# A change to a kernel

A Trainium2 kernel in Tile. Each change is traced through the code before it is run; then its result is given, and at the end why.

## The inputs

From the reference program:

~~~python
D_MODEL = 1024
BATCH = 1
SEQ = 512
DEPTH = 1
PLE_DIM = 256
DN_HEADS = 4
DN_HEAD_DIM = 128
DN_WIDTH = DN_HEADS * DN_HEAD_DIM
CONV_WIDTH = 4
CHUNK = 64
DA_HEADS = 4
DA_HEAD_DIM = 64
DA_V_DIM = 2 * DA_HEAD_DIM
DA_QK_WIDTH = DA_HEADS * 2 * DA_HEAD_DIM
DA_WIDTH = DA_HEADS * DA_V_DIM
Q_BLOCK = 128
N_GROUPS = 4
EXPERTS_PER_GROUP = 4
N_EXPERTS = N_GROUPS * EXPERTS_PER_GROUP
TOP_K_IN_GROUP = 2
EXPERT_FF = 256
IN_SIZES = (3 * DN_WIDTH, DN_WIDTH, DN_HEADS, DN_HEADS, DA_QK_WIDTH, DA_QK_WIDTH, DA_WIDTH, 2 * D_MODEL)
IN_DIM = sum(IN_SIZES)
LN_EPS = 1e-5
RMS_EPS = 1e-6
kernel_name = 'hybrid_deltanet_diffattn_hmoe_deepnorm'
_first_inputs = setup_inputs
_narrow_inputs = setup_inputs
~~~

The reference program's inputs, by name, type and shape:

~~~text
x: float32 [1, 512, 1024]
p: float32 [1, 1, 512, 256]
emb_ln_g: float32 [1024]
emb_ln_b: float32 [1024]
w_in: float32 [1, 1024, 5640]
b_in: float32 [1, 5640]
conv_w: float32 [1, 4, 1536]
dn_a_log: float32 [1, 4]
dn_dt_bias: float32 [1, 4]
dn_norm_w: float32 [1, 128]
w_dn_o: float32 [1, 512, 1024]
da_lq1: float32 [1, 64]
da_lk1: float32 [1, 64]
da_lq2: float32 [1, 64]
da_lk2: float32 [1, 64]
da_subln_w: float32 [1, 128]
w_da_o: float32 [1, 512, 1024]
w_out: float32 [1, 1024, 1024]
ln1_g: float32 [1, 1024]
ln1_b: float32 [1, 1024]
w_router_group: float32 [1, 1024, 4]
b_router_group: float32 [1, 4]
w_router_expert: float32 [1, 1024, 16]
b_router_expert: float32 [1, 16]
w_exp_gate: float32 [1, 16, 1024, 256]
w_exp_up: float32 [1, 16, 1024, 256]
w_exp_down: float32 [1, 16, 256, 1024]
w_ple_gate: float32 [1, 1024, 1024]
b_ple_gate: float32 [1, 1024]
w_ple_proj: float32 [1, 256, 1024]
ln2_g: float32 [1, 1024]
ln2_b: float32 [1, 1024]
~~~

## The kernel

This version passes the check below. Parts that the changes do not touch are left out, as marked.

~~~python
import math
from contextlib import ExitStack, contextmanager
import concourse.bass as bass
import concourse.tile as tile
from concourse import mybir
from concourse._compat import with_exitstack
F32 = mybir.dt.float32
F32R = mybir.dt.float32r
BF16 = mybir.dt.bfloat16
I32 = mybir.dt.int32
AF = mybir.ActivationFunctionType
OP = mybir.AluOpType
AX = mybir.AxisListType
PSUM = bass.MemoryType.PSUM
DRAM = bass.MemoryType.DRAM
S = 512
D = 1024
NT = 4
NE = 16
ALPHA = 2.0 ** 0.25
LN_EPS = 1e-5
RMS_EPS = 1e-6
LAM_INIT = 0.8 - 0.6 * math.exp(-0.3 * 0)
BIG = 1e30
PGW = (262, 262, 262, 258)
PW = 504
C_EMBG, C_EMBB, C_BIN, C_CONV, C_DNW, C_SUB = 0, 8, 16, 56, 104, 105
NCOL = 106
R_ALOG, R_DT, R_LQ, R_LK = 0, 4, 8, 136
R_BB, R_BPG = 264, 784
R_EG, R_EB, R_G1, R_B1, R_G2, R_B2 = 1828, 2852, 3876, 4900, 5924, 6948
NROW = 7972
K_ID, K_U, K_ONE, K_CAP, K_M1, K_M2, K_IOTA, K_PID = 0, 128, 256, 384, 512, 576, 640, 768
K_DESC = 773
K_DIST = 780
NCST = 780 + 512
NKEEP = 780
NB, NM, NM2, NX, NY = 19, 13, 7, 3, 2
LOADS, SPLITS, PGL, AHEAD, PRE, LSLOPE, LMIN = 7, 2, 8, 3, 4, 0.5, 3
def steps(gen):
    for _ in gen:
        pass
def weave(main, side, per):
    n = 0
    live = True
    for _ in main:
        n += 1
        if live and n % per == 0:
            live = next(side, None) is not None
    for _ in side:
        pass
@with_exitstack
def block_kernel(ctx, tc, x, pT, wA, wB, wO, wM, wPG, wPP, wE, wD, cols, rows, consts, out):
    nc = tc.nc
    PE, DVE, ACT, POOL = nc.tensor, nc.vector, nc.scalar, nc.gpsimd
    cp = ctx.enter_context(tc.tile_pool(name="cp", bufs=1))
    bp = ctx.enter_context(tc.tile_pool(name="bp", bufs=NB))
    sp = ctx.enter_context(tc.tile_pool(name="sp", bufs=3))
    mps = ExitStack()
    mp = mps.enter_context(tc.tile_pool(name="mp", bufs=NM))
    pg = ctx.enter_context(tc.tile_pool(name="pg", bufs=3, space=PSUM))
    pt = ctx.enter_context(tc.tile_pool(name="pt", bufs=5, space=PSUM))
    dp = ctx.enter_context(tc.tile_pool(name="dp", bufs=1, space=DRAM))
    n_tiles = [0]
    mids = [mp]
    def nm(base):
        n_tiles[0] += 1
        return f"{base}_{n_tiles[0]}"
    def big(shape, dt=F32, name="big"):
        return bp.tile([128] + list(shape), dt, name=nm(name), tag="B")
    def mid(shape, dt=F32, name="mid"):
        return mids[-1].tile([128] + list(shape), dt, name=nm(name), tag="M")
    def small(w, dt=F32, name="small"):
        return cp.tile([128, w], dt, name=nm(name))
    def tiny(w, name, dt=F32):
        return sp.tile([128, w], dt, name=name, tag="tiny4")
    def bank(name="ps"):
        return pt.tile([128, 512], F32, name=nm(name), tag="T")
    def gbank(name="pg"):
        return pg.tile([128, 512], F32, name=nm(name), tag="G")
    def h4(ap):
        return ap.rearrange("p (h d) -> p h d", h=4)
    def bc(ap2, n):
        return ap2.rearrange("p (h o) -> p h o", o=1).to_broadcast([128, 4, n])
    def row_ap(off, n):
        return bass.AP(tensor=rows.tensor, offset=rows.offset + off, ap=[[0, 128], [1, n]])
    @contextmanager
    def strict(*engines):
        traced = nc.cur_bb.bb.instructions
        n0 = len(traced)
        yield
        for eng in engines:
            mine = [i for i in traced[n0:] if i.engine == eng.engine]
            for a_, b_ in zip(mine, mine[1:]):
                tc.add_manual_dep(b_, a_.name, mybir.DependencyInfo(mybir.DependencyClass.NoSync, mybir.DependencyReason.DATA),
                                  reason="program order")
    def behind(eng):
        return tc.issue_after(next(i for i in reversed(nc.cur_bb.bb.instructions) if i.engine == eng.engine))
    cst = cp.tile([128, NKEEP], F32, name="cst")
    emb = big([2, 1024], name="emb")
    xt = [big([2, 1024], name="x") for _ in range(2)]
    ptile = big([2, 512], name="ptile")
    def load_x(t):
        nc.sync.dma_start(xt[t // 2][:, t % 2, :], x[t * 128:(t + 1) * 128, :])
    load_x(0)
    nc.sync.dma_start(cst[:, 0:K_CAP], consts[:, 0:K_CAP])
    nc.sync.dma_start(ptile, pT)
    col = cp.tile([128, NCOL], F32, name="col")
    ident = cst[:, K_ID:K_ID + 128]
    upper = cst[:, K_U:K_U + 128]
    ones = cst[:, K_ONE:K_ONE + 128]
    cap = cst[:, K_CAP:K_CAP + 128]
    iota = cst[:, K_IOTA:K_IOTA + 128]
    pid = cst[:, K_PID:K_PID + 4]
    dummy = cst[:, K_PID + 4:K_PID + 5]
    desc = cst[:, K_DESC:K_DESC + 4]
    half = cp.tile([128, 32], F32, name="half")
    POOL.memset(half[:, :16], -0.5)
    POOL.memset(half[:, 16:], 0.5)
    junk = cp.tile([128, 128], F32, name="junk")
    def pool_pow(out_ap, in_ap, n, neg=True):
        e = half[:, 0:n] if neg else half[:, 16:16 + n]
        POOL.tensor_tensor(out_ap, in_ap, e, op=OP.pow)
    stream = [("PP", 0, wPP, [2, 1024])]
    for c in range(2):
        stream.append(("B", c, wB[c], [8, 260]))
    for c in range(12):
        stream.append(("A", c, wA[c], [8, 256]))
    for a in range(2):
        for j in range(2):
            stream.append(("A", 12 + 4 * a + 2 * j, wA[12 + 4 * a + 2 * j], [8, 256]))
            stream.append(("A", 13 + 4 * a + 2 * j, wA[13 + 4 * a + 2 * j], [8, 256]))
            stream.append(("O", (a, j), wO[a, j], [4, 512]))
    for c in range(4):
        stream.append(("M", c, wM[c], [4, 512]))
    for c in range(3):
        stream.append(("PG", c, wPG[c], [8, 262]))
    for e in range(NE):
        stream.append(("E", (e, 0), wE[e, 0], [4, 512]))
        stream.append(("E", (e, 1), wE[e, 1], [4, 512]))
        if e:
            stream.append(("D", e - 1, wD[e - 1], [2, 1024]))
        if e == 4 - PRE:
            stream.append(("PG", 3, wPG[3], [8, 262]))
    stream.append(("D", NE - 1, wD[NE - 1], [2, 1024]))
    where = {(k, i): n for n, (k, i, _, _) in enumerate(stream)}
    raw, parts = {}, {}
    nload, nsplit = [0], [0]
    def flat(ap, nd):
        return ap if nd == 2 else ap.rearrange("p a b -> p (a b)")
    def load_to(n):
        while nload[0] < min(n, len(stream)):
            i = nload[0]
            k, _, src, shp = stream[i]
            raw[i] = big(shp, name="w" + k)
            nc.sync.dma_start(flat(raw[i], 3), flat(src, 3))
            nload[0] += 1
    def split_to(n):
        while nsplit[0] < min(n, 2 * len(stream)):
            i, j = divmod(nsplit[0], 2)
            k, _, _, shp = stream[i]
            load_to(i + 1)
            n2, w = shp[0] // 2, shp[1]
            r = raw[i][:, j * n2:(j + 1) * n2, :]
            hl = big([2, n2, w], F32R, name="s" + k)
            ACT.activation(hl[:, 0], r, AF.Copy)
            DVE.tensor_tensor(hl[:, 1], r, hl[:, 0].bitcast(F32), op=OP.subtract)
            parts[i, j] = hl
            if j:
                raw.pop(i)
            nsplit[0] += 1
    def weights(kind, idx, loads=3, splits=2):
        n = where[kind, idx]
        n2 = stream[n][3][0] // 2
        load_to(n + 1 + loads)
        def get(k, sl=slice(None)):
            j, kk = divmod(k, n2)
            split_to(2 * n + j + 1 + splits)
            hl = parts[n, j]
            return hl[:, 0, kk, sl], hl[:, 1, kk, sl]
        return get
    def mm3(ps, n, term):
        for i in range(n):
            (lh, ll), (rh, rl) = term(i)
            PE.matmul(ps, lh, rh, start=i == 0, stop=False)
            PE.matmul(ps, lh, rl, start=False, stop=False)
            PE.matmul(ps, ll, rh, start=False, stop=i == n - 1)
            yield 1
    load_to(1)
    nc.sync.dma_start(emb.rearrange("p a b -> p (a b)"), row_ap(R_EG, 2048))
    load_x(1)
    load_x(2)
    load_x(3)
    load_to(3)
    nc.sync.dma_start(col, cols)
    nc.sync.dma_start(cst[:, K_CAP:], consts[:, K_CAP:NKEEP])
    rw = small(R_LQ, name="rw")
    nc.sync.dma_start(rw, row_ap(0, R_LQ))
    bb = [mid([260], name="bb") for _ in range(2)]
    for i in range(2):
        nc.sync.dma_start(bb[i], row_ap(R_BB + 260 * i, 260))
    ppd = dp.tile([S, D], F32, name="ppd")
    pth = big([2, 512], F32R, name="pth")
    ptl = big([2, 512], F32R, name="ptl")
    def split_p():
        ACT.activation(pth, ptile, AF.Copy)
        DVE.tensor_tensor(ptl, ptile, pth.bitcast(F32), op=OP.subtract)
    def ple_proj():
        w = weights("PP", 0, loads=2, splits=0)
        po = [big([2, 1024], name="PPo") for _ in range(2)]
        for t in range(NT):
            tq = slice(t * 128, (t + 1) * 128)
            for nh in range(2):
                ps = gbank()
                sl = slice(nh * 512, (nh + 1) * 512)
                yield from mm3(ps, 2, lambda k: ((pth[:, k, tq], ptl[:, k, tq]), w(k, sl)))
                ACT.activation(po[t // 2][:, t % 2, sl], ps, AF.Copy, scale=0.5 / ALPHA)
            nc.sync.dma_start(ppd[tq, :], po[t // 2][:, t % 2, :])
    hTh = [big([4, 512], F32R, name="hTh") for _ in range(2)]
    hTl = [big([4, 512], F32R, name="hTl") for _ in range(2)]
    h0d = dp.tile([S, D], F32, name="h0d")
    def row_stats(src, r, eps):
        st = sp.tile([128, 2, 6], F32, name="bnst")
        mv = sp.tile([128, 2], F32, name="bnmv", tag="tiny4")
        for i in range(2):
            DVE.bn_stats(st[:, i, :], src[:, i * 512:(i + 1) * 512])
        DVE.bn_aggr(mv, st)
        ve = tiny(1, "bnve")
        DVE.tensor_scalar(ve, mv[:, 1:2], eps, None, op0=OP.add)
        pool_pow(r, ve, 1)
        return mv[:, 0:1]
    rstd0 = small(4, name="rstd0")
    def affine(ht, mu, r, gb):
        DVE.scalar_tensor_tensor(ht, ht, mu, gb[:, 0, :], op0=OP.subtract, op1=OP.mult)
        DVE.scalar_tensor_tensor(ht, ht, r, gb[:, 1, :], op0=OP.mult, op1=OP.add)
    def norm_rows(ht, r, gb, eps=LN_EPS):
        affine(ht, row_stats(ht, r, eps), r, gb)
    def turn_rows(ht, hh, hl, tq):
        for kk in range(2):
            ps = bank("psh")
            for k in range(4):
                PE.transpose(ps[:, k * 128:(k + 1) * 128], ht[:, (kk * 4 + k) * 128:(kk * 4 + k + 1) * 128], ident)
            ACT.activation(hh[kk][:, :, tq], h4(ps), AF.Copy)
            DVE.tensor_tensor(hl[kk][:, :, tq], h4(ps), hh[kk][:, :, tq].bitcast(F32), op=OP.subtract)
    def x_rows(t):
        return xt[t // 2][:, t % 2, :]
    def stats0(t):
        return row_stats(x_rows(t), rstd0[:, t:t + 1], LN_EPS)
    def keep0(t):
        nc.sync.dma_start(h0d[t * 128:(t + 1) * 128, :], x_rows(t))
    def turn0(t):
        turn_rows(x_rows(t), hTh, hTl, slice(t * 128, (t + 1) * 128))
    nmu0 = small(4, name="nmu0")
    ss0 = small(4, name="ss0")
    def sums0(t):
# ... lines 256 to 264 left out
        DVE.tensor_tensor(nmu, nmu, rs, op=OP.mult)
        ACT.activation(x_rows(t), x_rows(t), AF.Identity, bias=nmu, scale=rs)
        POOL.tensor_tensor(x_rows(t), x_rows(t), emb[:, 0, :], op=OP.mult)
        yield 1
    def shifted0(t):
        DVE.tensor_tensor(x_rows(t), x_rows(t), emb[:, 1, :], op=OP.add)
    def hk(k):
        return hTh[k // 4][:, k % 4, :], hTl[k // 4][:, k % 4, :]
    def cut(pair, tq):
        return pair[0][:, tq], pair[1][:, tq]
    ple = ple_proj()
    def ple_steps(n):
        for _ in range(n):
            next(ple, None)
# ... lines 279 to 316 left out
    VB = big([4, 520], name="VB")
    def vda(c, t):
        w = weights("B", c)
        ps = gbank()
        tq = slice(t * 128, (t + 1) * 128)
        steps(mm3(ps[:, :260], 8, lambda k: (cut(hk(k), tq), w(k))))
        DVE.tensor_tensor(VB[:, t, c * 260:(c + 1) * 260], ps[:, :260], bb[c], op=OP.add)
    with strict(PE, DVE, ACT):
        vda(0, 0)
# ... lines 326 to 333 left out
    def proj(c, use):
        w = weights("A", c)
        for i in range(2):
            ps = gbank()
            yield from mm3(ps, 8, lambda k: (w(k, slice(i * 128, (i + 1) * 128)), hk(k)))
            use(2 * c + i, ps)
    def bcol(b):
        return col[:, C_BIN + b:C_BIN + b + 1]
    def conv_to(dst, b0):
        def use(b, ps):
            pad = mid([515], name="pad")
            POOL.memset(pad[:, 0:3], 0.0)
            w = [col[:, C_CONV + 4 * b + j:C_CONV + 4 * b + j + 1] for j in range(4)]
            ACT.activation(pad[:, 3:515], ps, AF.Identity, bias=bcol(b))
            acc = mid([512], name="acc")
            ACT.activation(acc, ps, AF.Identity, bias=bw3[:, b:b + 1], scale=w[3])
            for j in range(3):
                DVE.scalar_tensor_tensor(acc, pad[:, j:j + 512], w[j], acc, op0=OP.mult, op1=OP.add)
            th = mid([512], name="th")
            ACT.activation(th, acc, AF.Tanh, scale=0.5)
            DVE.scalar_tensor_tensor(dst[:, b - b0, :], th, 1.0, acc, op0=OP.add, op1=OP.mult)
        return use
    def projs(c0, use):
        yield from proj(c0, use)
        yield from proj(c0 + 1, use)
    KT = big([4, 512], name="KT")
    steps(projs(0, conv_to(KT, 0)))
    b2 = cp.tile([128, 4, 4], F32, name="b2")
    ACT.activation(b2, VB[:, :, 256:260], AF.Tanh, scale=0.5)
    DVE.tensor_scalar(b2, b2, 1.0, 0.5, op0=OP.add, op1=OP.mult)
    ax = cp.tile([128, 4, 4], F32, name="ax")
    DVE.tensor_tensor(ax, VB[:, :, 516:520],
                      rw[:, R_DT:R_DT + 4].rearrange("p (o h) -> p o h", o=1).to_broadcast([128, 4, 4]), op=OP.add)
    aa = cp.tile([128, 4, 4], F32, name="aa")
    DVE.scalar_tensor_tensor(aa, ax, -1.0, ax, op0=OP.mult, op1=OP.max)
    ACT.activation(aa, aa, AF.Exp, scale=-1.0)
    DVE.tensor_scalar(aa, aa, 1.0, None, op0=OP.add)
    ACT.activation(aa, aa, AF.Ln)
    gg = cp.tile([128, 4, 4], F32, name="gg")
    DVE.scalar_tensor_tensor(gg, ax, 0.0, aa, op0=OP.max, op1=OP.add)
# ... lines 374 to 379 left out
    PT = big([4, 4, 128], name="PT")
    AT = big([4, 4, 128], name="AT")
    X = big([4, 4, 128], name="X")
    T = big([4, 4, 128], name="T")
    KG = big([3, 4, 128], name="KG")
    PX = big([2, 32, 32], name="PX")
    PB, XB = PX[:64, 0], PX[:64, 1]
    PBd = dp.tile([4, 4, 4, 32, 32], F32, name="PBd")
    XBd = dp.tile([4, 4, 4, 32, 32], F32, name="XBd")
    def hcol(a, c, h):
        return a[:, c * 4 + h:c * 4 + h + 1]
    def prep_k():
# ... lines 392 to 413 left out
        DVE.tensor_tensor(ww, rc, b2f, op=OP.mult)
        DVE.tensor_scalar(nw, ww, -1.0, None, op0=OP.mult)
        DVE.tensor_scalar(se, se, 0.25, None, op0=OP.mult)
        pool_pow(sv, se, 16, neg=False)
        yield 1
        for c in range(4):
# ... lines 420 to 424 left out
            E = AT[:, c]
# ... lines 426 to 433 left out
            P_ = PT[:, c]
# ... lines 435 to 440 left out
        nc.sync.dma_start(PB, PBd.rearrange("c b h j i -> (c b h) j i"))
        POOL.memset(XB, 0.0)
        POOL.memset(XB.rearrange("p a b -> p (a b)")[:, 0:1024:33], 1.0)
        POOL.memset(X, 0.0)
        TB = mid([256], name="TB")[:64]
        for i in range(31, 0, -1):
# ... lines 447 to 459 left out
    QT = big([4, 512], name="QT")
    VT = big([4, 512], name="VT")
    def qv():
        yield from projs(2, conv_to(QT, 4))
        yield from projs(4, conv_to(VT, 8))
    weave(qv(), prep_k(), 1)
    ZG = big([4, 512], name="ZG")
    OR = big([4, 4, 128], name="OR")
    def zgate(b, ps):
        zb = mid([512], name="zb")
        ACT.activation(zb, ps, AF.Identity, bias=bcol(b))
        th = mid([512], name="zth")
        ACT.activation(th, zb, AF.Tanh, scale=0.5)
        DVE.scalar_tensor_tensor(ZG[:, b - 12, :], th, 1.0, zb, op0=OP.add, op1=OP.mult)
    KA = big([4, 512], name="KA")
    QA = big([4, 512], name="QA")
    def to_qa(b, ps):
        ACT.activation(QA[:, b - 16, :], ps, AF.Identity, bias=nbq[:, b - 16:b - 15], scale=-0.125)
    def to_ka(b, ps):
        ACT.activation(KA[:, b - 20, :], ps, AF.Identity, bias=bcol(b))
    def zqk():
        yield from proj(7, zgate)
        yield from projs(8, to_qa)
        yield from projs(10, to_ka)
    def inverse():
# ... lines 485 to 501 left out
        def ev(a):
            return a.rearrange("p h (n t s) -> p h n t s", n=2, t=2)[:, :, :, 0, :]
        def od(a):
            return a.rearrange("p h (n t s) -> p h n t s", n=2, t=2)[:, :, :, 1, :]
        def q4(a):
            return a.rearrange("p (h n s) -> p h n s", h=4, n=2)
        mk = cst[:, K_M1:K_M1 + 64].rearrange("p (o n s) -> p o n s", o=1, n=2).to_broadcast([128, 4, 2, 32])
        Zs = []
        for c in range(4):
# ... lines 511 to 513 left out
            Z = mid([4, 128], name="Z")
            POOL.memset(Z, 0.0)
            DVE.tensor_tensor(ev(Z), q4(pz[:, 0:256]), mk, op=OP.mult)
            Zs.append(Z)
            yield 1
        for c in range(4):
# ... lines 520 to 528 left out
        for c in range(4):
# ... lines 530 to 532 left out
            Z = mid([4, 64], name="Z2")
            ACT.activation(Z[64:128].rearrange("p h s -> p (h s)"), pz[64:128, 0:256], AF.Copy)
            Zs.append(Z)
            yield 1
        for c in range(4):
# ... lines 538 to 542 left out
    def scan():
        ST = None
        for c in range(4):
# ... lines 546 to 548 left out
            for h in range(4):
                PE.transpose(psv[:, h * 128:(h + 1) * 128], VT[:, h, tk], ident)
            vs = mid([4, 128], name="vs")
            for h in range(4):
                ACT.activation(vs[:, h, :], psv[:, h * 128:(h + 1) * 128], AF.Copy, scale=hcol(sv, c, h))
# ... lines 554 to 563 left out
            for h in range(4):
                PE.matmul(py[:, h * 128:(h + 1) * 128], X[:, c, h, :], vs[:, h, :], start=True, stop=True)
            vt = mid([4, 128], name="vt")
            DVE.tensor_tensor(vt, h4(py), bc(ww[:, c4], 128), op=OP.mult)
            yield 1
            if c < 3:
# ... lines 570 to 572 left out
                SN = mid([4, 128], name="ST")
# ... lines 574 to 579 left out
            if c:
                pqs = bank("pqs")
                for h in range(4):
                    PE.matmul(pqs[:, h * 128:(h + 1) * 128], QT[:, h, tk], ST[:, h, :], start=True, stop=True)
                os_ = mid([4, 128], name="os")
                for h in range(4):
                    ACT.activation(os_[:, h, :], pqs[:, h * 128:(h + 1) * 128], AF.Copy, scale=hcol(eg, c, h))
# ... lines 587 to 594 left out
            if c < 3:
                ST = SN
# ... lines 597 to 603 left out
    OHL = {}
    def split_o(c, po, norm, gate):
        tk = slice(c * 128, (c + 1) * 128)
        oh, ol = OHL[norm]
        f = mid([4, 128], name="of")
        if gate is not None:
            DVE.scalar_tensor_tensor(f, h4(po), dnw[:, 0:1], gate[:, :, tk], op0=OP.mult, op1=OP.mult)
            ACT.activation(oh[:, :, tk], f, AF.Copy)
        else:
            DVE.tensor_scalar(f, h4(po), dnw[:, 1:2], None, op0=OP.mult)
            ACT.activation(oh[:, :, tk], h4(po), AF.Copy, scale=dnw[:, 1:2])
        DVE.tensor_tensor(ol[:, :, tk], f, oh[:, :, tk].bitcast(F32), op=OP.subtract)
    def dn_out():
        OHL[0] = (big([4, 512], F32R, name="OH"), big([4, 512], F32R, name="OL"))
        for c in range(4):
            po = bank("po")
            for h in range(4):
                PE.transpose(po[:, h * 128:(h + 1) * 128], OR[:, c, h, :], ident)
            split_o(c, po, 0, ZG)
            yield 1
    def delta():
        yield from inverse()
        yield from scan()
        yield from dn_out()
    steps(proj(6, zgate))
    weave(zqk(), delta(), 1)
    ltm = mid([2, 64], name="ltm")
    lqk = mid([256], name="lqk")
    nc.sync.dma_start(lqk, row_ap(R_LQ, 256))
    lsum = small(4, name="lsum")
    DVE.tensor_tensor(ltm.rearrange("p a b -> p (a b)"), lqk[:, 0:128], lqk[:, 128:256], op=OP.mult)
    DVE.tensor_reduce(lsum[:, 0:2], ltm, axis=AX.X, op=OP.add)
    ACT.activation(lsum[:, 0:2], lsum[:, 0:2], AF.Exp)
    DVE.tensor_tensor(lsum[:, 2:3], lsum[:, 1:2], lsum[:, 0:1], op=OP.subtract)
    DVE.tensor_scalar(lsum[:, 3:4], lsum[:, 2:3], -LAM_INIT, None, op0=OP.add)
    nlam = lsum[:, 3:4]
    AB = big([4, 512], name="AB")
# ... lines 641 to 643 left out
    def attention():
        OHL[1] = (big([4, 512], F32R, name="AH"), big([4, 512], F32R, name="AL"))
        st = {}
        def score(i):
# ... lines 648 to 650 left out
            if h == 0:
                st["s0", qt] = sp.tile([128, 4], F32, name="s0", tag="s0")
# ... lines 653 to 655 left out
            for m in range(2):
                ps = bank("psc")
                PE.matmul(ps[:, :kl], QA[m * 64:(m + 1) * 64, h, tq], KA[m * 64:(m + 1) * 64, h, :kl], start=True, stop=True)
                tt = mid([512], name="tt")
                DVE.tensor_tensor_reduce(tt[:, :kl], ps[:, :kl], AB[:, h, 512 - kl:], scale=1.0, scalar=3.0e38, op0=OP.add,
                                         op1=OP.min, accum_out=mn[:, m:m + 1])
                ACT.activation(tt[:, :kl], tt[:, :kl], AF.Exp, bias=mn[:, m:m + 1], scale=-1.0,
                               accum_out=(s0[:, h:h + 1] if m == 0 else s1))
                P01.append(tt)
            DVE.reciprocal(cc, s1)
            DVE.tensor_scalar(cc, cc, s0[:, h:h + 1], nlam, op0=OP.mult, op1=OP.mult)
            DVE.scalar_tensor_tensor(P01[0][:, :kl], P01[1][:, :kl], cc, P01[0][:, :kl], op0=OP.mult, op1=OP.add)
            st["a", i] = P01[0]
        def turn(i):
            qt, h = divmod(i, 4)
            a = st.pop(("a", i))
            ps = bank("pat")
            for k in range(qt + 1):
                PE.transpose(ps[:, k * 128:(k + 1) * 128], a[:, k * 128:(k + 1) * 128], ident)
            aT = mid([512], name="aT")
            ACT.activation(aT[:, :(qt + 1) * 128], ps[:, :(qt + 1) * 128], AF.Copy)
            st["aT", i] = aT
        def value(i):
# ... lines 679 to 686 left out
            if h == 3:
# ... lines 688 to 694 left out
                pool_pow(r4, e4, 4)
                on = mid([4, 128], name="on")
                DVE.tensor_tensor(on, h4(po), bc(r4, 128), op=OP.mult)
                st["on", qt] = on
        def finish(qt):
            on = st.pop(("on", qt))
            ps = bank("pot")
            for h in range(4):
                PE.transpose(ps[:, h * 128:(h + 1) * 128], on[:, h, :], ident)
            split_o(qt, ps, 1, None)
# ... lines 705 to 718 left out
    MHL = {}
    def mixing(a):
        for j in range(2):
            ths = []
            def gate(b, ps):
                th = mid([512], name="gth")
                ACT.activation(th, ps, AF.Tanh, bias=hb[:, b - 24:b - 23], scale=0.5)
                ths.append(th)
            for jj in range(2):
                yield from proj(12 + 4 * a + 2 * j + jj, gate)
# ... lines 729 to 751 left out
    mids.append(ctx.enter_context(tc.tile_pool(name="mq", bufs=NM2)))
    hp = ctx.enter_context(tc.tile_pool(name="hp", bufs=2))
    MH, ML = MHL[0], MHL[1]
    ln1 = big([2, 1024], name="ln1")
    nc.sync.dma_start(ln1.rearrange("p a b -> p (a b)"), row_ap(R_G1, 2048))
    h1d = dp.tile([S, D], F32, name="h1d")
# ... lines 758 to 762 left out
    LG = cp.tile([128, 4, 20], F32, name="LG")
    acc = dp.tile([S + 128, D], F32, name="acc")
    def two(hi, lo, k):
        return hi[k // 4][:, k % 4, :], lo[k // 4][:, k % 4, :]
    def wout(nh, t):
        tq = slice(t * 128, (t + 1) * 128)
        ps = gbank()
        w = [weights("M", 2 * nh + i, loads=4, splits=3) for i in range(2)]
        steps(mm3(ps, 8, lambda k: (cut(two(MH, ML, k), tq), w[k // 4](k % 4))))
        s1 = h1[t // 2][:, t % 2, nh * 512:(nh + 1) * 512]
        DVE.scalar_tensor_tensor(s1, ps, 0.5 / ALPHA, s1, op0=OP.mult, op1=OP.add)
    def ln1_rows(t):
        tq = slice(t * 128, (t + 1) * 128)
        ht = h1[t // 2][:, t % 2, :]
        norm_rows(ht, rstd1[:, t:t + 1], ln1, LN_EPS / ALPHA ** 2)
        nc.sync.dma_start(h1d[tq, :], ht)
        nc.sync.dma_start(acc[tq, PW:], ht[:, PW:])
    def ln1_turn(t):
        turn_rows(h1[t // 2][:, t % 2, :], H1H, H1L, slice(t * 128, (t + 1) * 128))
    def gate_p(c, t):
        n = PGW[c]
        c0 = sum(PGW[:c])
        w = weights("PG", c, loads=PGL)
        tq = slice(t * 128, (t + 1) * 128)
        ps = gbank()
        steps(mm3(ps[:, :n], 8, lambda k: (cut(two(H1H, H1L, k), tq), w(k, slice(0, n)))))
        o = 20 if c == 0 else 0
        if c == 0:
            DVE.tensor_tensor(LG[:, t, :], ps[:, :20], bpg[:, 0:20], op=OP.add)
        return ps, n, o, c0
    def gate_p_use(c, t, ps, n, o, c0):
        xb = mid([262], name="xb")
        d0 = c0 + o - 20
        e0 = d0 - PW * (c // 2)
        pp = PP[c // 2][:, t, e0:e0 + n - o]
        DVE.tensor_tensor(xb[:, :n - o], ps[:, o:n], bpg[:, c0 + o:c0 + n], op=OP.add)
        ACT.activation(xb[:, :n - o], xb[:, :n - o], AF.Tanh, scale=0.5)
        DVE.scalar_tensor_tensor(pp, xb[:, :n - o], 1.0, pp, op0=OP.add, op1=OP.mult)
        if c < 2:
            DVE.tensor_tensor(pp, h1[t // 2][:, t % 2, d0:d0 + n - o], pp, op=OP.add)
        if c == 1:
            nc.sync.dma_start(acc[t * 128:(t + 1) * 128, 0:PW], PP[0][:, t, :])
    for t in range(NT):
        wout(0, t)
    PP = [big([4, PW], name="PP"), big([4, D - PW], name="PP")]
# ... lines 808 to 814 left out
    RT = {}
    def route():
        def t3(n, name, dt=F32):
            return cp.tile([128, 4, n], dt, name=nm(name))
        def t1(name):
            return cp.tile([128, 4], F32, name=nm(name))
        def b3(a, n):
            return a.rearrange("p (t o) -> p t o", o=1).to_broadcast([128, 4, n])
        descb = desc.rearrange("p (o e) -> p o e", o=1).to_broadcast([128, 4, 4])
        def first_max(src, name):
            m = t1(name + "m")
            DVE.tensor_reduce(m, src, axis=AX.X, op=OP.max)
            q = t3(4, name + "q")
            DVE.tensor_tensor(q, src, b3(m, 4), op=OP.is_equal)
            DVE.tensor_tensor(q, q, descb, op=OP.mult)
            f = t1(name + "f")
            DVE.tensor_reduce(f, q, axis=AX.X, op=OP.max)
            DVE.tensor_tensor(q, q, b3(f, 4), op=OP.is_equal)
            return m, q
        rl = LG[:, :, 0:4]
        m, og = first_max(rl, "rg")
        ex = t3(4, "ex")
        DVE.tensor_tensor(ex, rl, b3(m, 4), op=OP.subtract)
        ACT.activation(ex, ex, AF.Exp)
        gs = t1("gs")
        DVE.tensor_reduce(gs, ex, axis=AX.X, op=OP.add)
        DVE.tensor_scalar(gs, gs, 2.0 * ALPHA, None, op0=OP.mult)
        gv = t1("gv")
        DVE.reciprocal(gv, gs)
        pr = cp.tile([128, 4, 4, 4], F32, name="rpr")
        l4 = t3(4, "l4")
        for t in range(4):
            DVE.tensor_tensor(pr[:, t], LG[:, t, 4:20].rearrange("p (g e) -> p g e", g=4),
                              og[:, t, :].rearrange("p (g o) -> p g o", o=1).to_broadcast([128, 4, 4]), op=OP.mult)
            DVE.tensor_reduce(l4[:, t, :], pr[:, t].rearrange("p g e -> p e g"), axis=AX.X, op=OP.add)
        m1, o1 = first_max(l4, "r1")
        DVE.scalar_tensor_tensor(l4, o1, -BIG, l4, op0=OP.mult, op1=OP.add)
        m2, o2 = first_max(l4, "r2")
        x2 = t1("x2")
        DVE.tensor_tensor(x2, m2, m1, op=OP.subtract)
        ACT.activation(x2, x2, AF.Exp)
        den = t1("den")
        DVE.tensor_scalar(den, x2, 1.0, None, op0=OP.add)
        DVE.reciprocal(den, den)
        W12 = cp.tile([128, 8], F32, name="W12")
        DVE.tensor_tensor(W12[:, 0:4], gv, den, op=OP.mult)
        DVE.tensor_tensor(W12[:, 4:8], W12[:, 0:4], x2, op=OP.mult)
        R = cp.tile([128, 8, 48], F32, name="Rr")
        mx = cp.tile([128, 4, 16], BF16, name="mx")
        for c, o_ in enumerate((o1, o2)):
            for t in range(4):
                DVE.tensor_tensor(R[:, c * 4 + t, 32:48].rearrange("p (g e) -> p g e", g=4),
                                  og[:, t, :].rearrange("p (g o) -> p g o", o=1).to_broadcast([128, 4, 4]),
                                  o_[:, t, :].rearrange("p (o e) -> p o e", o=1).to_broadcast([128, 4, 4]), op=OP.mult)
        DVE.tensor_tensor(mx, R[:, 0:4, 32:48], R[:, 4:8, 32:48], op=OP.add)
        ob = cp.tile([128, 128], BF16, name="ob")
        DVE.tensor_copy(ob, ones)
        ub = cp.tile([128, 128], BF16, name="ub")
        DVE.tensor_tensor(ub, upper, ident, op=OP.subtract)
        yield 1
        pp = bank("ppos")
        PE.matmul(pp[:, 0:64], ub, mx.rearrange("p a b -> p (a b)"), start=True, stop=False)
        for t in range(3):
            PE.matmul(pp[:, (t + 1) * 16:64], ob, mx[:, t:t + 1, :].to_broadcast([128, 3 - t, 16]), start=False, stop=t == 2)
        pc = bank("pcnt")
        for t in range(4):
            PE.matmul(pc[:, 0:16], ob, mx[:, t, :], start=t == 0, stop=t == 3)
        for c in range(2):
            DVE.tensor_tensor(R[:, c * 4:c * 4 + 4, 0:16], R[:, c * 4:c * 4 + 4, 32:48],
                              pp[:, 0:64].rearrange("p (t e) -> p t e", t=4), op=OP.mult)
        pos = cp.tile([128, 8], F32, name="pos")
        DVE.tensor_reduce(pos, R[:, :, 0:16], axis=AX.X, op=OP.add)
        for c in range(2):
            DVE.tensor_tensor(R[:, c * 4:c * 4 + 4, 0:16], R[:, c * 4:c * 4 + 4, 32:48], b3(pid, 16), op=OP.mult)
        DVE.tensor_tensor(R[:, :, 16:32], R[:, :, 32:48],
                          W12.rearrange("p (t o) -> p t o", o=1).to_broadcast([128, 8, 16]), op=OP.mult)
        cn = cp.tile([128, 17], F32, name="cn")
        DVE.tensor_copy(cn[:, 0:16], pc[:, 0:16])
        DVE.tensor_reduce(cn[:, 16:17], cn[:, 0:16], axis=AX.X, op=OP.max)
        ci = cp.tile([128, 17], I32, name="ci")
        DVE.tensor_copy(ci, cn)
        RT["n"], RT["R"], RT["pos"] = ci, R, pos
        yield 1
        RT["g"], RT["s"], RT["w"] = slots(0)
    def slots(b):
        pos = RT["pos"]
        if b:
            pos = sp.tile([128, 8], F32, name="posb", bufs=1)
            DVE.tensor_scalar(pos, RT["pos"], -128.0 * b, None, op0=OP.add)
        pi = bank("pidx")
        for c in range(8):
            oh = mid([128], name="oh")
            DVE.tensor_scalar(oh, iota, pos[:, c:c + 1], None, op0=OP.is_equal)
            PE.matmul(pi[:, 0:48], oh, RT["R"][:, c, :], start=c == 0, stop=c == 7)
        tg = cp.tile([128, 16], I32, name=nm("tg"))
        DVE.tensor_copy(tg, pi[:, 0:16])
        tw = cp.tile([128, 16], F32, name=nm("tw"))
        DVE.tensor_copy(tw, pi[:, 16:32])
        tf = cp.tile([128, 16], F32, name=nm("tf"))
        DVE.tensor_scalar(tf, pi[:, 32:48], ndum, dummy, op0=OP.mult, op1=OP.add)
        DVE.tensor_tensor(tf, tf, pi[:, 0:16], op=OP.add)
        ts_ = cp.tile([128, 16], I32, name=nm("ts"))
        DVE.tensor_copy(ts_, tf)
        if not b:
            RT["row"] = tf
        return tg, ts_, tw
    def half_slot(name):
        return hp.tile([128, 1024], F32, name=nm(name), tag=name, bufs=NX if name == "xr" else NY)
    def gather(idxg):
        xr = half_slot("xr")
        POOL.indirect_dma_start(out=xr, out_offset=None, in_=h1d, in_offset=bass.IndirectOffsetOnAxis(ap=idxg, axis=0))
        return xr
    def turn_x(xr, split):
        xT = big([2, 8, 128], F32R if split else F32, name="xT")
        for kk in range(2):
            ps = bank("psx")
            for k in range(4):
                PE.transpose(ps[:, k * 128:(k + 1) * 128], xr[:, (kk * 4 + k) * 128:(kk * 4 + k + 1) * 128], ident)
            ks = slice(kk * 4, kk * 4 + 4)
            ACT.activation(xT[:, 0, ks, :], h4(ps), AF.Copy)
            if split:
                DVE.tensor_tensor(xT[:, 1, ks, :], h4(ps), xT[:, 0, ks, :].bitcast(F32), op=OP.subtract)
        return xT
    def up(xT, gu, mmul):
        ps = gbank("pup")
        steps(mmul(ps, 8, lambda k: ((xT[:, 0, k, :], xT[:, 1, k, :]), gu(k))))
        th = mid([512], name="eth")
        ACT.activation(th[:, :256], ps[:, :256], AF.Tanh, scale=0.5)
        DVE.scalar_tensor_tensor(th[:, :256], th[:, :256], 1.0, ps[:, :256], op0=OP.add, op1=OP.mult)
        DVE.tensor_tensor(th[:, 256:], th[:, :256], ps[:, 256:], op=OP.mult)
        return th
    def turn_h(th, split):
        ps = bank("psf")
        for f in range(2):
            PE.transpose(ps[:, f * 128:(f + 1) * 128], th[:, 256 + f * 128:256 + (f + 1) * 128], ident)
        hT = mid([2, 2, 128], F32R if split else F32, name="hT")
        p3 = ps[:, :256].rearrange("p (k d) -> p k d", k=2)
        ACT.activation(hT[:, 0], p3, AF.Copy)
        if split:
            DVE.tensor_tensor(hT[:, 1], p3, hT[:, 0].bitcast(F32), op=OP.subtract)
        return hT
    def down(hT, dw, wcol, idxs, mmul, keep=None):
        y = half_slot("y") if keep is None else None
        for nh in range(2):
            ps = gbank("pdn")
            sl = slice(nh * 512, (nh + 1) * 512)
            steps(mmul(ps, 2, lambda f: ((hT[:, 0, f, :], hT[:, 1, f, :]), dw(f, sl))))
            if keep is not None:
                ACT.activation(keep[:, 0, sl], ps, AF.Copy, scale=wcol)
                DVE.scalar_tensor_tensor(keep[:, 1, sl], ps, wcol, keep[:, 0, sl].bitcast(F32), op0=OP.mult, op1=OP.subtract)
                continue
            ACT.activation(y[:, sl], ps, AF.Copy, scale=wcol)
        if keep is not None:
            return
        POOL.indirect_dma_start(out=acc, out_offset=bass.IndirectOffsetOnAxis(ap=idxs, axis=0), in_=y, in_offset=None,
                                compute_op=OP.add)
    def ecol(n, e):
        return RT[n][:, e:e + 1]
    for t in range(3):
        gate_p_use(0, t, *gate_p(0, t))
    ln1_turn(3)
    q = gate_p(1, 0)
    p3 = gate_p(0, 3)
    rt = route()
    next(rt)
    gate_p_use(1, 0, *q)
    q = [gate_p(1, 1), gate_p(1, 2)]
    gate_p_use(0, 3, *p3)
    for t in (1, 2):
        gate_p_use(1, t, *q[t - 1])
    units = [(1, 3)] + [(c, t) for c in (2, 3) for t in range(NT)]
    def unit():
        if units:
            c, t = units.pop(0)
            gate_p_use(c, t, *gate_p(c, t))
    unit()
    next(rt)
    q = gate_p(*units[0])
    steps(rt)
    rows_of = {e: gather(ecol("g", e)) for e in range(AHEAD)}
    gate_p_use(*units.pop(0), *q)
    for _ in range(PRE - 1):
        unit()
    zero = mid([512], name="zero")
    POOL.memset(zero, 0.0)
    for i in range(2):
        nc.sync.dma_start(acc[S:S + 128, i * 512:(i + 1) * 512], zero)
    xTs = {0: turn_x(rows_of.pop(0), True)}
    hTs = {}
    def ahead(e):
        return max(LOADS - int(e * LSLOPE), LMIN)
    def finish_expert(e):
        down(hTs.pop(e), weights("D", e, loads=ahead(e), splits=SPLITS), ecol("w", e), ecol("s", e), mm3)
    for e in range(NE):
        if e + AHEAD < NE:
            rows_of[e + AHEAD] = gather(ecol("g", e + AHEAD))
        gus = [weights("E", (e, i), loads=ahead(e), splits=SPLITS) for i in range(2)]
        th = up(xTs.pop(e), lambda k: gus[k // 4](k % 4), mm3)
        if e + 1 < NE:
            xTs[e + 1] = turn_x(rows_of.pop(e + 1), True)
        if e:
            finish_expert(e - 1)
        hTs[e] = turn_h(th, True)
        unit()
    ln2 = big([2, 1024], name="ln2")
    nc.sync.dma_start(ln2.rearrange("p a b -> p (a b)"), row_ap(R_G2, 2048))
    to_row = big([4, 128], F32R, name="to_row")
    for t in range(NT):
        DVE.tensor_scalar(to_row[:, t, :], iota, 128.0 * t, RT["row"][:, NE - 1:NE], op0=OP.add, op1=OP.is_equal)
    ylast = big([2, 1024], F32R, name="ylast")
    down(hTs.pop(NE - 1), weights("D", NE - 1), ecol("w", NE - 1), None, mm3, keep=ylast)
    def mm1(ps, n, term):
        for i in range(n):
            (l, _), (r, _) = term(i)
            PE.matmul(ps, l, r, start=i == 0, stop=i == n - 1)
            yield 1
    top = nc.values_load(RT["n"][:1, 16:17], min_val=0, max_val=S)
    with tc.If(top > 128):
        gd = dp.tile([3, 128, 16], I32, name="ovg")
        sd = dp.tile([3, 128, 16], I32, name="ovs")
        wd = dp.tile([3, 128, 16], F32, name="ovw")
        for b in range(1, 4):
            tg, ts_, tw = slots(b)
            nc.sync.dma_start(gd[b - 1], tg)
            nc.sync.dma_start(sd[b - 1], ts_)
            nc.sync.dma_start(wd[b - 1], tw)
        with tc.For_i(0, NE, 1) as e:
            cnt = nc.values_load(RT["n"][:1, bass.ds(e, 1)], min_val=0, max_val=S)
            for b in range(1, 4):
                with tc.If(cnt > 128 * b):
                    ig, is_, iw = tiny(1, "ig", I32), tiny(1, "is", I32), tiny(1, "iw")
                    nc.sync.dma_start(ig, gd[b - 1, :, bass.ds(e, 1)])
                    nc.sync.dma_start(is_, sd[b - 1, :, bass.ds(e, 1)])
                    nc.sync.dma_start(iw, wd[b - 1, :, bass.ds(e, 1)])
                    we = [big([4, 512], name="we") for _ in range(2)]
                    for kh in range(2):
                        nc.sync.dma_start(flat(we[kh], 3), wE[bass.ds(e, 1), kh].rearrange("o p a b -> (o p) (a b)"))
                    wd_ = big([2, 1024], name="wd")
                    nc.sync.dma_start(flat(wd_, 3), wD[bass.ds(e, 1)].rearrange("o p a b -> (o p) (a b)"))
                    xT = turn_x(gather(ig), False)
                    hT = turn_h(up(xT, lambda k: (we[k // 4][:, k % 4, :], None), mm1), False)
                    down(hT, lambda f, sl: (wd_[:, f, sl], None), iw, is_, mm1)
    at = [big([2, 1024], name="at") for _ in range(2)]
    for t in range(NT):
        r = at[t // 2][:, t % 2, :]
        nc.sync.dma_start(r, acc[t * 128:(t + 1) * 128, :])
        POOL.tensor_tensor(r[:, PW:], r[:, PW:], PP[1][:, t, :], op=OP.add)
    CUT = 640
    for t in range(NT):
        r = at[t // 2][:, t % 2, :]
        rs = sp.tile([128, 2], F32, name="rs")
        for nh in range(2):
            ps = bank("plast")
            sl = slice(nh * 512, (nh + 1) * 512)
            for i in range(2):
                PE.matmul(ps, to_row[:, t, :], ylast[:, i, sl], start=i == 0, stop=i == 1)
            DVE.tensor_tensor_reduce(r[:, sl], ps, r[:, sl], scale=1.0, scalar=0.0, op0=OP.add, op1=OP.add,
                                     accum_out=rs[:, nh:nh + 1])
        nmu, ss, sd, nb = (sp.tile([128, 1], F32, name=n) for n in ("nmu", "ss", "sd", "nb"))
        DVE.tensor_scalar(nmu, rs[:, 0:1], rs[:, 1:2], -1.0 / D, op0=OP.add, op1=OP.mult)
        z = big([1024], name="z")
        ACT.activation(z, r, AF.Square, bias=nmu, accum_out=ss)
        DVE.tensor_scalar(ss, ss, 1.0 / D, LN_EPS / ALPHA ** 2, op0=OP.mult, op1=OP.add)
        pool_pow(sd, ss, 1)
        DVE.tensor_tensor(nb, nmu, sd, op=OP.mult)
        ACT.activation(z, r, AF.Identity, bias=nb, scale=sd)
        for eng, sl in ((DVE, slice(0, CUT)), (POOL, slice(CUT, D))):
            eng.tensor_tensor(z[:, sl], z[:, sl], ln2[:, 0, sl], op=OP.mult)
            eng.tensor_tensor(z[:, sl], z[:, sl], ln2[:, 1, sl], op=OP.add)
        nc.sync.dma_start(out[t * 128:(t + 1) * 128, :], z)
def lay_out(i):
    import numpy as np
    a = {k: np.asarray(v) for k, v in i.items()}
    f = np.float32
    w = a["w_in"][0]
    def kblk(m):
        n = m.shape[1]
        return m.reshape(-1, 128, n).transpose(1, 0, 2)
    starts = [512, 768, 0, 256, 1024, 1280, 1536, 1792, 2056, 2312, 2568, 2824]
    starts += [3592 + 256 * j for j in range(8)]
    wA = np.stack([kblk(w[:, s:s + 256]) for s in starts])
    wB = np.stack([kblk(np.concatenate([w[:, 3080:3336], w[:, 2048:2052]], 1)),
                   kblk(np.concatenate([w[:, 3336:3592], w[:, 2052:2056]], 1))])
    od, oa = a["w_dn_o"][0], a["w_da_o"][0]
    wO = np.stack([np.stack([kblk(m[:, j * 512:(j + 1) * 512]) for j in range(2)]) for m in (od, oa)])
    wo = a["w_out"][0]
    wM = np.stack([kblk(wo[kh * 512:(kh + 1) * 512, nh * 512:(nh + 1) * 512]) for nh in range(2) for kh in range(2)])
    pgm = np.concatenate([a["w_router_group"][0], a["w_router_expert"][0], a["w_ple_gate"][0]], 1)
    wPG = np.zeros((4, 128, 8, 262), f)
    c = 0
    for j, n in enumerate(PGW):
        wPG[j, :, :, :n] = kblk(pgm[:, c:c + n])
        c += n
    wPP = kblk(a["w_ple_proj"][0])
    gu = np.concatenate([a["w_exp_gate"][0], a["w_exp_up"][0]], 2)
    wE = gu.reshape(16, 2, 4, 128, 512).transpose(0, 1, 3, 2, 4)
    wD = a["w_exp_down"][0].reshape(16, 2, 128, 1024).transpose(0, 2, 1, 3)
    bi = a["b_in"][0]
    cols = np.zeros((128, NCOL), f)
    cols[:, C_EMBG:C_EMBG + 8] = a["emb_ln_g"].reshape(8, 128).T
    cols[:, C_EMBB:C_EMBB + 8] = a["emb_ln_b"].reshape(8, 128).T
    bstart = [s + 128 * j for s in starts for j in range(2)]
    cstart = bstart[:12]
    for n, s in enumerate(bstart):
        cols[:, C_BIN + n] = bi[s:s + 128]
    for n, s in enumerate(cstart):
        cols[:, C_CONV + 4 * n:C_CONV + 4 * n + 4] = a["conv_w"][0][:, s:s + 128].T
    cols[:, C_DNW] = a["dn_norm_w"][0]
    cols[:, C_SUB] = a["da_subln_w"][0]
    rows = np.concatenate([
# ... lines 1125 to 1133 left out
    cst[:, K_ONE:K_ONE + 128] = 1.0
    cst[:, K_CAP:K_CAP + 128] = np.where(p <= j, 0.0, -BIG)
    j32 = np.array([0, 64]).repeat(32) + np.tile(np.arange(32), 2)
    cst[:, K_M1:K_M1 + 64] = (p // 32) == (j32[None, :] // 32 + 1)
# ... lines 1138 to 1142 left out
    dist = 384 + p - np.arange(512)[None, :]
    cst[:, K_DIST:K_DIST + 512] = np.where(dist >= 0, dist, BIG)
    arrays = {
        "x": a["x"].reshape(S, D), "pT": a["p"].reshape(S, 256).T.reshape(2, 128, S).transpose(1, 0, 2),
        "wA": wA, "wB": wB, "wO": wO, "wM": wM, "wPG": wPG, "wPP": wPP, "wE": wE, "wD": wD,
        "cols": cols, "rows": rows, "consts": cst}
    return {k: np.ascontiguousarray(v) for k, v in arrays.items()}
_ARGS = ["x", "pT", "wA", "wB", "wO", "wM", "wPG", "wPP", "wE", "wD", "cols", "rows", "consts"]
def kernel(**inputs):
    import concourse.bacc as _bacc
    import concourse.tile as _tile
    from concourse.bass_utils import run_bass_kernel_spmd as _run
    arrays = lay_out(inputs)
    nc = _bacc.Bacc("TRN2", target_bir_lowering=False, num_devices=1)
    args = [nc.dram_tensor(n, arrays[n].shape, mybir.dt.from_np(arrays[n].dtype), kind="ExternalInput").ap() for n in _ARGS]
    out = nc.dram_tensor("out", (S, D), F32, kind="ExternalOutput").ap()
    with _tile.TileContext(nc) as tc:
        block_kernel(tc, *args, out)
    r = _run(nc, [arrays], core_ids=[0])
    return r.results[0]["out"].reshape(1, S, D)
~~~

## The check

Each version is built for the chip and then run in the instruction-level simulator with its race detector on. The run must end, and the outputs must be finite and agree with the reference within bounds. A version can fail by a data race, a semaphore race, a deadlock, NaN or inf, wrong values, a read of memory that it has not written, or a refusal by the build. The simulator fills memory that was never written with NaN and refuses most reads of bytes that still belong to an earlier tile. Tile gives a tile its slot at its first write; tiles of one tag take their slots in the order in which the code first writes them, while other ready work may be reordered; a deadlock over slots is found when the kernel is built.

## Change 1, to the kernel above

~~~diff
--- before.py
+++ after.py
@@ -36,7 +36,8 @@
 NCST = 780 + 512
 NKEEP = 780
 NB, NM, NM2, NX, NY = 19, 13, 7, 3, 2
-LOADS, SPLITS, PGL, AHEAD, PRE, LSLOPE, LMIN = 7, 2, 8, 3, 4, 0.5, 3
+DEEP, FIRST = 2, 0
+LOADS, SPLITS, PGL, AHEAD, PRE, LSLOPE, LMIN = 6, 2, 8, 3, 4, 0.25, 3
 def steps(gen):
     for _ in gen:
         pass
@@ -136,9 +137,11 @@
     for c in range(3):
         stream.append(("PG", c, wPG[c], [8, 262]))
     for e in range(NE):
+        if e == NE - 1:
+            stream.append(("D", e - 1, wD[e - 1], [2, 1024]))
         stream.append(("E", (e, 0), wE[e, 0], [4, 512]))
         stream.append(("E", (e, 1), wE[e, 1], [4, 512]))
-        if e:
+        if 0 < e < NE - 1:
             stream.append(("D", e - 1, wD[e - 1], [2, 1024]))
         if e == 4 - PRE:
             stream.append(("PG", 3, wPG[3], [8, 262]))
@@ -146,6 +149,7 @@
     where = {(k, i): n for n, (k, i, _, _) in enumerate(stream)}
     raw, parts = {}, {}
     nload, nsplit = [0], [0]
+    loads = []
     def flat(ap, nd):
         return ap if nd == 2 else ap.rearrange("p a b -> p (a b)")
     def load_to(n):
@@ -154,6 +158,10 @@
             k, _, src, shp = stream[i]
             raw[i] = big(shp, name="w" + k)
             nc.sync.dma_start(flat(raw[i], 3), flat(src, 3))
+            loads.append(nc.cur_bb.bb.instructions[-1])
+            if i >= where["E", (FIRST, 0)]:
+                tc.add_manual_dep(loads[i], loads[i - DEEP].name,
+                                  mybir.DependencyInfo(mybir.DependencyClass.Sync, mybir.DependencyReason.DATA), reason="few loads in flight")
             nload[0] += 1
     def split_to(n):
         while nsplit[0] < min(n, 2 * len(stream)):
@@ -903,7 +911,7 @@
             DVE.tensor_scalar(pos, RT["pos"], -128.0 * b, None, op0=OP.add)
         pi = bank("pidx")
         for c in range(8):
-            oh = mid([128], name="oh")
+            oh = sp.tile([128, 128], F32, name="oh", tag="oh")
             DVE.tensor_scalar(oh, iota, pos[:, c:c + 1], None, op0=OP.is_equal)
             PE.matmul(pi[:, 0:48], oh, RT["R"][:, c, :], start=c == 0, stop=c == 7)
         tg = cp.tile([128, 16], I32, name=nm("tg"))
@@ -920,9 +928,13 @@
         return tg, ts_, tw
     def half_slot(name):
         return hp.tile([128, 1024], F32, name=nm(name), tag=name, bufs=NX if name == "xr" else NY)
+    gathers = []
     def gather(idxg):
         xr = half_slot("xr")
-        POOL.indirect_dma_start(out=xr, out_offset=None, in_=h1d, in_offset=bass.IndirectOffsetOnAxis(ap=idxg, axis=0))
+        if len(gathers) < NX:
+            DVE.memset(xr, 0.0)
+        gathers.append(xr)
+        POOL.indirect_dma_start(out=xr, out_offset=None, in_=h1d, in_offset=bass.IndirectOffsetOnAxis(ap=idxg, axis=0), bounds_check=S - 1, oob_is_err=False)
         return xr
     def turn_x(xr, split):
         xT = big([2, 8, 128], F32R if split else F32, name="xT")
@@ -991,7 +1003,7 @@
     next(rt)
     q = gate_p(*units[0])
     steps(rt)
-    rows_of = {e: gather(ecol("g", e)) for e in range(AHEAD)}
+    rows_of = {e: gather(ecol("s", e)) for e in range(AHEAD)}
     gate_p_use(*units.pop(0), *q)
     for _ in range(PRE - 1):
         unit()
@@ -1007,12 +1019,14 @@
         down(hTs.pop(e), weights("D", e, loads=ahead(e), splits=SPLITS), ecol("w", e), ecol("s", e), mm3)
     for e in range(NE):
         if e + AHEAD < NE:
-            rows_of[e + AHEAD] = gather(ecol("g", e + AHEAD))
+            rows_of[e + AHEAD] = gather(ecol("s", e + AHEAD))
+        if e == NE - 1:
+            finish_expert(e - 1)
         gus = [weights("E", (e, i), loads=ahead(e), splits=SPLITS) for i in range(2)]
         th = up(xTs.pop(e), lambda k: gus[k // 4](k % 4), mm3)
         if e + 1 < NE:
             xTs[e + 1] = turn_x(rows_of.pop(e + 1), True)
-        if e:
+        if 0 < e < NE - 1:
             finish_expert(e - 1)
         hTs[e] = turn_h(th, True)
         unit()
@@ -1051,7 +1065,7 @@
                         nc.sync.dma_start(flat(we[kh], 3), wE[bass.ds(e, 1), kh].rearrange("o p a b -> (o p) (a b)"))
                     wd_ = big([2, 1024], name="wd")
                     nc.sync.dma_start(flat(wd_, 3), wD[bass.ds(e, 1)].rearrange("o p a b -> (o p) (a b)"))
-                    xT = turn_x(gather(ig), False)
+                    xT = turn_x(gather(is_), False)
                     hT = turn_h(up(xT, lambda k: (we[k // 4][:, k % 4, :], None), mm1), False)
                     down(hT, lambda f, sl: (wd_[:, f, sl], None), iw, is_, mm1)
     at = [big([2, 1024], name="at") for _ in range(2)]
~~~

### Trace

1. Hunks, in order.
 - Constants: `DEEP, FIRST = 2, 0`; `LOADS` goes 7 to 6 and `LSLOPE` 0.5 to 0.25.
 - `stream`: D 14 now precedes E (15, 0) and (15, 1).
 - `load_to`: each weight load from E (0, 0) on gets a Sync dependency on the load two before it. This touches the SP queue and tag "B" slots.
 - `slots`: `oh` moves from tag "M" to a tag "oh" in `sp`, 3 buffers of 512 bytes.
 - `gather`: a DVE memset for the first `NX` tiles, then an indirect DMA with `bounds_check=S - 1, oob_is_err=False`. This touches tag "xr" in `hp`.
 - Call sites: gather indices change from "g" to "s", in the overflow block too.
 - Expert loop: `finish_expert(14)` moves ahead of the up-projection of expert 15.

2. Does `loads[i - DEEP]` index correctly? Before E the stream holds 1 PP, 2 B, 12 A, 12 A and O, 4 M and 3 PG entries, 34 in all, so E (0, 0) is number 34. `load_to` appends exactly once per trip from 0, so `loads[34]` depends on `loads[32]`, 35 on 33, and the last on the one two before it. The argument order is that of `strict`: the later instruction first, then the earlier one's name. `instructions[-1]` directly follows `nc.sync.dma_start`. Every edge points backwards in the code, so the edges alone form no cycle.

3. Does the new stream order agree with its users?
 - At e = 14, `finish_expert(13)` uses D 13, which was appended in iteration 14 because 0 < 14 < 15.
 - At e = 15, the stream gives D 14, E (15, 0), E (15, 1). The loop calls `finish_expert(14)` first and then fetches `gus`, the same order. D 15 is last in both.
 - `hTs[14]` was set at the end of trip 14, so `hTs.pop(14)` finds it.
 Nothing is skipped or used twice.

4. Can the altered lookahead exhaust the 19 "B" slots?
 - `ahead`: e = 0 gives 6 (was 7), e = 4 gives 5 (was 5), e = 8 gives 4 (was 3), e = 12 and 15 give 3.
 - It is therefore deeper than before at e = 6 to 11. The four `units` left on entering the loop end at e = 3, after which the four tiles of H1H and H1L have no reader.
 - A rough middle trip at e = 8: one `PP`, about five raw tiles, four E halves, two D halves, two halves split ahead, two `xT`. That is about 16, below 19.
 The exact lifetimes depend on lines left out, but the printed lines show no circular wait.

5. Is `oh` in `sp` safe and does it fit? Its first write is the DVE compare and its reader is the matmul of the same trip. Three slots rotate over eight trips, and Tile waits for the matmul before reuse. Growth is 3 × 512 = 1536 bytes per partition. The total cannot be formed, because several `cp` tiles sit in lines left out, so nothing is concluded from it.

6. What does index "s" hold? `tf` is occupancy × `ndum` + `dummy` + token, and `ts_` is its int32 copy. An empty slot has zeros in `pi`, so its index is `dummy`. The definition of `ndum` and the value of `dummy` are left out. `acc` has `S + 128` rows and rows S to S + 127 are zeroed, which fits dummy rows from 512 up; occupied slots must yield the token, since the scatter already uses this index. Against `bounds_check=S - 1` the empty slots are out of range, and with `oob_is_err=False` they are skipped and write nothing into `xr`.

7. Are there empty slots? There are 512 tokens with two choices each, 1024 assignments over 16 experts with 128 slots each in the first block, 2048 slots. At least half of those slots are empty, whatever the routing.

8. Who writes the skipped rows for the first trips? Gathers 0, 1 and 2 come from `range(AHEAD)`, with `len(gathers)` at 0, 1, 2, all below `NX` = 3. `DVE.memset(xr, 0.0)` covers all 128 rows, and Tile orders the DMA after it since both write the tile. Skipped rows read as zero. These three trips close, the memset being legal on DVE into fp32 SBUF.

9. Who writes them afterwards? At e = 0 the loop calls `gather(ecol("s", 3))` with `len(gathers)` = 3, so there is no memset. `half_slot("xr")` makes a new tile in a tag with three buffers, so it takes the bytes of an earlier `xr`. The DMA writes only rows whose index is at most 511. Then `turn_x` reads `xr[:, ...]` on all 128 partitions as a transpose input. The skipped rows still hold the earlier tile's bytes, and no write under the new name has touched them. The same holds in the middle, e = 5 gathering expert 8, and at the last gather, e = 12 gathering expert 15.

10. Would those bytes do numerical harm? In step 8's slots they descend from zeros or real `h1d` rows, so they are finite. Transposing keeps each token to its own column. In `down` an empty slot has `wcol` = 0, and its scatter goes to a dummy row that is never read for the output. So wrong values or NaN do not follow. The check, however, has a separate rule: it refuses most reads of bytes that still belong to an earlier tile. The zeroing of only the first three tiles answers the NaN fill, not this rule.

11. Could Tile's ordering close it? The slot wait on the earlier transposes orders reuse, but an order does not write the missing rows. The Trainium skill does not say whether a skipped index counts as a write of its destination row; if the simulator credited the whole destination operand, the read would go through. The printed lines supply no actual write.

12. Remaining places. The overflow block's `gather(is_)` has the same uncovered rows, later than the main loop and only if `top > 128`. `is_` is loaded before the gather and serves two reads, which is harmless. The scatter of expert 14 now precedes the matmuls of expert 15, and accesses to `acc` remain ordered through its tile.

13. Weighing. The load chain, stream order and lookahead close on printed code. The space sum stays open but its growth is small. The strongest finding is step 9: from the fourth gather on, empty rows of a reused "xr" slot are read by PE without being written for that tile, which happens on every schedule. The forecast is a refused read of another tile's leftover data. The doubt is whether the simulator credits the full destination of an indirect DMA, in which case the finite leftovers are harmless and the version passes.

Verdict before the run: it reads memory that it has not written, or goes out of bounds (chance of passing: 42 in 100).

### Result

The version passed the check.

## Why change 1 passed

A near version produced NaN or inf:

~~~text
NonfiniteError: psx_599_4293 has 136 nan elements, 0.20751953125%
~~~

From that version to this one:

~~~diff
--- before.py
+++ after.py
@@ -929,6 +929,10 @@
     def half_slot(name):
         return hp.tile([128, 1024], F32, name=nm(name), tag=name, bufs=NX if name == "xr" else NY)
+    gathers = []
     def gather(idxg):
         xr = half_slot("xr")
+        if len(gathers) < NX:
+            DVE.memset(xr, 0.0)
+        gathers.append(xr)
         POOL.indirect_dma_start(out=xr, out_offset=None, in_=h1d, in_offset=bass.IndirectOffsetOnAxis(ap=idxg, axis=0), bounds_check=S - 1, oob_is_err=False)
         return xr
~~~

The easiest place to break is an empty slot's row of `xr`. Its index is out of range for `bounds_check=S - 1, oob_is_err=False`, so the gather leaves that row alone, yet `turn_x` transposes all 128 rows.

The near version differs only in lacking `if len(gathers) < NX:` and `DVE.memset(xr, 0.0)`, with the `gathers` list that counts for them. Its message reports 136 NaN elements in a `psx` bank, the tile that `turn_x` fills; 136 of 128 × 512 is the printed 0.2075%. So skipped rows brought never-written bytes into the transpose. The message does not name the gather, so which one is likely an early one.

With the change, gathers 0, 1 and 2 zero their tiles before the DMA, and `NX` is 3, the number of "xr" slots. Later gathers leave at worst zeros or old `h1d` rows there, all finite. Each token keeps its own column in `xT` and its own partition after `up` and `down`, and an empty slot's `wcol` is 0. Zero times a finite value is zero; zero times NaN is NaN. That part comes from the code alone: the message stops at `psx`, before `wcol` is applied. The passing run, with reused slots, suggests that the simulator credits the gather with its whole destination; that credit is an inference.

On a chip. No chip run of this version is shown, and a pass in the simulator leaves that open.

The trace in hindsight. Step 9 went wrong as a finding: "no write under the new name has touched them". It assumed that the checker follows ownership row by row through an indirect DMA. Step 11 asked exactly this and left it open, yet step 13 still ranked the refusal first. The printed code shows `out=xr` as the whole tile, which favours credit for the whole operand, and a memset counted by `NX` is sensible only if later reuse is allowed. That was a hint, not proof.

Steps 8 and 10 held the real reasons. Step 10 is false for expert 15, though: `down(..., None, mm3, keep=ylast)` does no scatter to a dummy row. Its empty rows enter the matmul with `to_row`, summed over slots, and stay harmless because `wcol` makes them finite zeros; a NaN there would have spread to every token. The counts of 34 stream entries, four remaining units and the `ahead` values hold on recount.

To carry over. When a gather starts skipping out-of-range rows, check that every buffer slot gets finite contents before its first gather, and that each later use of a skipped row multiplies finite leftovers by zero. Do not forecast a stale-read refusal without settling whether the gather counts as writing its whole destination.
